# A change to a kernel

A Trainium2 kernel in Tile. Each change is traced through the code before it is run; then its result is given, and at the end why.

## The inputs

From the reference program:

~~~python
D_MODEL = 1024
BATCH = 1
SEQ = 256
DEPTH = 2
GRID_W = 64
CTX_LEN = 256
EPS = 1e-6
N_HEADS = 8
Q_LORA = 384
KV_LORA = 256
QK_NOPE = 64
QK_ROPE = 32
V_HEAD = 64
ROPE_BASE = 10000.0
Q_BLOCK = 128
ATTN_SCALE = (QK_NOPE + QK_ROPE) ** -0.5
HY_WIDTH = 512
HY_EMB = 17
HY_FILTER_HIDDEN = 64
HY_DECAY_MIN = -math.log(1e-2) / 1.5
HY_DECAY_MAX = -math.log(1e-2) / 0.3
D_FF = 2816
N_EXPERTS = 8
TOP_K = 2
N_DENSE = (DEPTH + 1) // 2
N_MOE = DEPTH // 2
KV_START = Q_LORA
HY_START = KV_START + KV_LORA + QK_ROPE
GATE_START = HY_START + 3 * HY_WIDTH
IN_COLS = GATE_START + 2 * D_MODEL
kernel_name = 'hybrid_mla_hyena_moe_dit_trunk'
~~~

The reference program's inputs, by name, type and shape:

~~~text
x: float32 [1, 256, 1024]
c: float32 [1, 1024]
ctx: float32 [1, 256, 1024]
c_ctx: float32 [1024]
w_mod: float32 [2, 1024, 6144]
b_mod: float32 [2, 6144]
norm1_g: float32 [2, 1024]
norm2_g: float32 [2, 1024]
w_in: float32 [2, 1024, 4256]
q_norm_g: float32 [2, 384]
kv_norm_g: float32 [2, 256]
w_uq: float32 [2, 384, 768]
w_uk: float32 [2, 256, 512]
w_uv: float32 [2, 256, 512]
hy_short_w: float32 [2, 3, 1536]
hy_short_b: float32 [2, 1536]
hy_w1: float32 [2, 17, 64]
hy_b1: float32 [2, 64]
hy_w2: float32 [2, 64, 64]
hy_b2: float32 [2, 64]
hy_w3: float32 [2, 64, 1024]
hy_freq: float32 [2, 64]
hy_decay: float32 [2, 2, 512]
hy_bias: float32 [2, 512]
w_br_attn: float32 [2, 512, 1024]
w_br_hy: float32 [2, 512, 1024]
w_out: float32 [2, 1024, 1024]
ffn_w_gate: float32 [1, 1024, 2816]
ffn_w_up: float32 [1, 1024, 2816]
ffn_w_down: float32 [1, 2816, 1024]
moe_router: float32 [1, 1024, 8]
moe_w_gate: float32 [1, 8, 1024, 2816]
moe_w_up: float32 [1, 8, 1024, 2816]
moe_w_down: float32 [1, 8, 2816, 1024]
final_g: float32 [1024]
~~~

## The kernel

This version passes the check below. Parts that the changes do not touch are left out, as marked.

~~~python
import math
from contextlib import ExitStack
import numpy as np
import concourse.bass as bass
import concourse.tile as tile
from concourse import mybir
F32 = mybir.dt.float32
F32R = mybir.dt.float32r
I32 = mybir.dt.int32
BF16 = mybir.dt.bfloat16
AF = mybir.ActivationFunctionType
OP = mybir.AluOpType
AX = mybir.AxisListType.X
D = 1024
DFF = 2816
NE = 8
EPS = 1e-6
SCALE = 96 ** -0.5
KV0, HY0, GT0 = 384, 672, 2208
MAGIC = 12582912.0
TWO_PI = 2.0 * math.pi
C1 = 6.28125
C2 = float(np.float32(np.int64((TWO_PI - C1) * 2 ** 21) / 2.0 ** 21))
C3 = TWO_PI - C1 - C2
PI_LO = 3.1415925
N_SLOT = 17
AHEAD = 2, 3
V_N1, V_N2, V_QN, V_KN, V_SB, V_HB, V_F1, V_F2, V_FR, V_SW, V_BM, V_COLS = 0, 8, 16, 19, 21, 33, 37, 38, 39, 40, 76, 124
def shape_constants():
# ... lines 30 to 36 left out
    col = np.tile(np.arange(64, dtype=np.float32), 4)
    ang = np.concatenate([r[:, None] * inv_freq, col[:, None] * inv_freq], -1).astype(np.float64)
    cos, sin = np.cos(ang), np.sin(ang)
    cc = np.concatenate([cos, cos], 1)
    ss = np.concatenate([-sin, sin], 1)
    one, z32 = np.ones((64, 512)), np.zeros((32, 256))
    rot = np.concatenate([np.concatenate([cc.T, np.ones((32, 256))], 1), np.concatenate([ss.T, z32], 1)], 0)
    qrope = np.stack([np.concatenate([one, rot], 0), np.concatenate([rot, one], 0)], 1)
    krope = np.concatenate([cc, ss], 1).reshape(2, 128, 64).transpose(1, 0, 2)
    f32 = np.float32
    tt = np.linspace(0.0, 1.0, n, dtype=f32)[:, None]
# ... lines 48 to 53 left out
    rev = np.broadcast_to(np.tile(8 - np.arange(8), 2), (128, 16))
# ... lines 55 to 58 left out
    def __init__(self, h, l, slot=None):
        self.h, self.l, self.slot = h, l, slot
class Stream:
    def __init__(self, nc, specs, raws, bufs, gone=None, raw_gone=None):
        self.nc, self.specs, self.raws, self.bufs, self.gone, self.raw_gone = nc, specs, raws, list(bufs), gone, raw_gone
        self.made, self.used, self.dead, self.ready, self.retired, self.fetched = 0, 0, 0, {}, [], []
    def fetch(self):
        raw = self.raws()
        for lo, hi, src, shape in self.specs[self.made + len(self.fetched)][2]:
            dst = raw[:, lo:hi]
            if shape:
                dst = dst.rearrange("p (a b) -> p a b", a=shape)
            self.nc.sync.dma_start(out=dst, in_=src)
        self.fetched.append(raw)
    def make(self):
# ... lines 74 to 91 left out
    def take(self, key, held=0):
# ... lines 93 to 106 left out
    def retire(self, buf):
        if buf in self.bufs:
            self.bufs.remove(buf)
            self.gone(buf)
        else:
            self.retired.append(buf)
def trunk(ctx, tc, T, out, dump=None, stop=None):
    nc = tc.nc
    dump = dump or (lambda *a: None)
    consts = ctx.enter_context(tc.tile_pool(name="consts", bufs=1))
    slots = ctx.enter_context(tc.tile_pool(name="slots", bufs=1))
    small = ctx.enter_context(tc.tile_pool(name="small", bufs=1))
    psum = ctx.enter_context(tc.tile_pool(name="psum", bufs=1, space=bass.MemoryType.PSUM))
    act, dve, pool, pe = nc.scalar, nc.vector, nc.gpsimd, nc.tensor
    uid = [0]
    def nm(s):
        uid[0] += 1
        return f"{s}_{uid[0]}"
    banks, held = list(range(8)), set()
    def PS(hold=None):
        k = next(b for b in banks if b not in held)
        banks.remove(k)
        banks.append(k)
        if hold is not None:
            held.add(k)
            hold.append(k)
        return psum.tile([128, 512], F32, name=nm("ps"), tag=f"bank{k}")
    def release(hold):
        held.difference_update(hold)
        for k in hold:
            banks.remove(k)
            banks.append(k)
        hold.clear()
    free = list(range(N_SLOT))
    class Slot:
        def __init__(self, k, t):
            self.k, self.t = k, t
    def slot(dtype, shape=None, name="s"):
        k = free.pop(0)
        t = slots.tile([128] + list(shape or [2048]), dtype, name=nm(name), tag=f"slot{k}")
        return Slot(k, t)
    def drop(*ss):
        for s in ss:
            free.append(s.k)
    def tmp(tag, shape, dtype=F32, bufs=2):
        return small.tile([128] + list(shape), dtype, name=nm(tag), tag=tag, bufs=bufs)
    def f(ap):
        return ap.bitcast(F32)
    def mm(o, l, r, a, b):
        pe.matmul(o, l, r, start=a, stop=b)
    def mm3(o, lh, ll, rh, rl, a, b):
        pe.matmul(o, lh, rh, start=a, stop=False)
        pe.matmul(o, lh, rl, start=False, stop=False)
        pe.matmul(o, ll, rh, start=False, stop=b)
    def copy(i, o, src):
        if i % 2:
            dve.tensor_copy(o, src)
        else:
            act.activation(o, src, AF.Copy)
    def split(*parts):
        for h, _, src in parts:
            act.activation(h, src, AF.Copy)
        for h, l, src in parts:
            dve.tensor_tensor(l, src, f(h), OP.subtract)
    def row_bcast(t, off, n):
        return bass.AP(tensor=t.tensor, offset=t.offset + off, ap=[[0, 128], [1, n]])
    def wap(w, r0, nk, c0, ncol):
        return w[r0:r0 + nk * 128, c0:c0 + ncol].rearrange("(k p) c -> p k c", p=128)
    misc = consts.tile([128, 288], F32, name="misc")[:, 0:274]
    act.dma_start(out=misc, in_=T["k_misc"][:, 0:274])
    ident, krope = misc[:, 0:128], misc[:, 128:256].rearrange("p (a b) -> p a b", a=2)
    rev, negt = misc[:, 256:272], misc[:, 272:274]
    ones_r = consts.tile([128, 128], F32R, name="ones_r")
# ... lines 180 to 183 left out
    ones_b = consts.tile([128, 1], BF16, name="ones_b")
    dve.tensor_copy(ones_b, t[:, 0:1])
    mhalf = consts.tile([128, 4], F32, name="mhalf")
    dve.memset(mhalf, -0.5)
    condT = consts.tile([128, 8, 2], F32, name="condT")
    vecs = consts.tile([128, 2, V_COLS], F32, name="vecs")
    modA = {}
    invS = [consts.tile([128, 4], F32, name=f"invS{l}") for l in range(2)]
    def setup_vectors():
        cond = tmp("t2", [512], bufs=3)
        nc.sync.dma_start(out=cond[0:8, 0:128], in_=T["c"].rearrange("a (k p) -> (a k) p", p=128))
        nc.sync.dma_start(out=cond[8:16, 0:128], in_=T["c_ctx"].rearrange("(k p) -> k p", p=128))
        act.activation(cond[0:16, 128:256], cond[0:16, 0:128], AF.Silu)
        p = PS()
        pe.transpose(p[:, 0:16], cond[0:16, 128:256], ident[0:16, 0:16])
        dve.tensor_copy(condT.rearrange("p k c -> p c k"), p[:, 0:16].rearrange("p (c k) -> p c k", c=2))
# ... lines 200 to 220 left out
        def fin():
            for part, rows, n in loaded:
                p = PS()
                pe.transpose(p[:, 0:n], rows[0:n, 0:128], ident[0:n, 0:n])
                a = 0
                for col, _, k in part:
                    dve.tensor_copy(vecs[:, :, col:col + k], p[:, a:a + 2 * k].rearrange("p (l k) -> p l k", l=2))
                    a += 2 * k
        return starts, fin
    def vcol(l, a, n=1):
        return vecs[:, l, a:a + n]
    consts.tile([128, 24], F32, name="fill")
    raw_t = consts.tile([128, 4, 1024], F32, name="raw")
    hl_t = [consts.tile([128, 2, 1024], F32R, name=f"hl{i}") for i in range(3)]
    ri = [0]
    def raw_next():
        ri[0] += 1
        return raw_t[:, (ri[0] - 1) % 4, :]
    def qk_parts(h, raw, l):
        res = []
        rq = raw[:, 0:576].rearrange("p (k e c) -> p k e c", k=3, e=2)
        hq, lq = (t[:, 0:768].rearrange("p (k e c) -> p k e c", k=3, e=2) for t in (h, l))
        for e, segs in ((0, ((0, 96, 0), (96, 16, 80), (112, 16, 64))),
                        (1, ((0, 32, 64), (32, 16, 80), (48, 16, 64), (64, 64, 0)))):
            for d, n, s in segs:
                res.append((hq[:, :, e, d:d + n], rq[:, :, e, s:s + n], lq[:, :, e, d:d + n]))
        res.append((h[:, 768:1024], raw[:, 576:832], l[:, 768:1024]))
        return res
# ... lines 249 to 254 left out
        def hy(c):
            specs.append((("hy", l, c), 1024, [(0, 1024, wap(w, 0, 8, HY0 + c * 128, 128), 8)], None))
        def qk(p):
            specs.append((("qk", l, p), 1024,
                          [(0, 576, wap(T["w_uq"][l], 0, 3, p * 192, 192), 3),
                           (576, 832, wap(T["w_uk"][l], 0, 2, p * 128, 128), 2)], qk_parts))
# ... lines 261 to 289 left out
    def lend(n):
        bufs = []
        for _ in range(n):
            sl = slot(F32R, [2, 1024], "lent")
            bufs.append(Buf(sl.t[:, 0], sl.t[:, 1], sl))
        ws.bufs.extend(bufs)
        def back():
            for buf in bufs:
                ws.retire(buf)
        return back
    def set_mod(key, sc, sh):
        neg = consts.tile([128, 8], F32, name="neg_%d_%d_%d" % key)
        dve.tensor_scalar(neg, sh, -1.0, None, OP.mult)
        modA[key] = (sc, sh, neg)
    def mod_first(loads, norms, done):
# ... lines 305 to 309 left out
        sel = consts.tile([128, 2, 2], F32, name="sel")
        dve.memset(sel, 0.0)
        for c in range(2):
            dve.memset(sel[:, c, c:c + 1], 1.0)
        acc = slot(F32, [2, 1024], "acc")
        cols = [[consts.tile([128, 8], F32, name=f"{n}_0_{c}") for n in ("sc1", "sh1", "neg1")] for c in range(2)]
        for c, (sc, sh, neg) in enumerate(cols):
            modA[1, 0, c] = (sc, sh, neg)
        loaded = [slot(F32, [2, 1024], "mod") for kc in range(8)]
        for q in range(2):
            for kc in range(8):
                src = w[kc * 128:(kc + 1) * 128, 0:2 * D].rearrange("p (i c) -> p i c", i=2)
                nc.sync.dma_start(out=loaded[kc].t[:, :, q * 512:(q + 1) * 512], in_=src[:, :, q * 512:(q + 1) * 512])
                loads(q, kc)
        for q in range(2):
            cs = slice(q * 512, (q + 1) * 512)
            p = PS(hold)
            mm(p, ones_r, zero_r, True, False)
            for kc in range(8):
                sh, sc = [loaded[kc].t[:, i, cs] for i in range(2)]
                mm(p[0:2, :], condT[:, kc, :], sc, False, False)
                if kc < (5, 3)[q]:
                    for c in range(2):
                        a = acc.t[:, c, cs]
                        if kc == 0:
                            dve.tensor_scalar(a, sh, condT[:, kc, c:c + 1], None, OP.mult)
                        else:
                            dve.scalar_tensor_tensor(a, sh, condT[:, kc, c:c + 1], a, OP.mult, OP.add)
                        if kc == (5, 3)[q] - 1:
                            mm(p[64:66, :], sel[:, c, :], a, False, False)
                else:
                    mm(p[64:66, :], condT[:, kc, :], sh, False, False)
                norms(q, kc)
            mm(p, ones_r, zero_r, False, True)
            rows = tmp("P", [512], bufs=6)
            for k in range(2):
# ... lines 346 to 349 left out
            p = p.rearrange("p (j i r) -> p i r j", j=4, i=2)
            k = slice(q * 4, q * 4 + 4)
            for c, (sc, sh, neg) in enumerate(cols):
                b1, b2 = vcol(0, V_BM + 8 + q * 4, 4), vcol(0, V_BM + q * 4, 4)
# ... lines 354 to 358 left out
        release(hold)
        drop(*loaded, acc)
    def mod_task(l, kind, ncond, finish):
        acc = []
        def step(kc):
            if kc == 0:
                acc.append(slot(F32, [2, 1024], "acc"))
            raw = raw_next()
            nc.sync.dma_start(out=raw, in_=T["w_mod"][l][kc * 128:(kc + 1) * 128, kind * D:(kind + 1) * D])
            for c in range(ncond):
                a = acc[0].t[:, c, :]
                if kc == 0:
                    dve.tensor_scalar(a, raw, condT[:, kc, c:c + 1], None, OP.mult)
                else:
                    dve.scalar_tensor_tensor(a, raw, condT[:, kc, c:c + 1], a, OP.mult, OP.add)
# ... lines 374 to 376 left out
        def last():
            finish(acc[0])
            drop(acc[0])
        last.defer = True
        return steps + [last]
    def defer(fn):
        fn.defer = True
        bg.insert(0, fn)
    def fin_feature(l, kind, ncond, dst, then=None):
        def go(acc):
            parts = []
            for c in range(ncond):
                a, part = acc.t[:, c, :], [tmp("P", [1024], BF16, bufs=6) for i in range(3)]
                act.activation(part[0], a, AF.Copy)
                dve.tensor_tensor(a, a, part[0], OP.subtract)
                act.activation(part[1], a, AF.Copy)
                dve.tensor_tensor(part[2], a, part[1], OP.subtract)
                parts.append(part)
            defer(lambda: end(parts))
        def end(parts):
            p = PS()
            for c, part in enumerate(parts):
                for j in range(8):
                    for i in range(3):
                        mm(p[:, c * 8 + j:c * 8 + j + 1], part[i][:, j * 128:(j + 1) * 128], ones_b, i == 0, i == 2)
            for c in range(ncond):
                dve.tensor_tensor(dst(c), p[:, c * 8:c * 8 + 8], vcol(l, V_BM + kind * 8, 8), OP.add)
            if then:
                then()
        return go
    bc = {}
    def fin_bcast(l, kind, ncond, key, half=0):
        def go(acc):
            if key not in bc:
                bc[key] = slot(F32, [2, 1024], "bc")
            s = bc[key]
            for c in range(ncond):
                d = s.t[:, c + half, :]
                pool.dma_start(out=d, in_=row_bcast(T["b_mod"], l * 6 * D + kind * D, D))
            sps = [slot(F32R, [2, 1024], "bsp") for c in range(ncond)]
            for c in range(ncond):
                split((sps[c].t[:, 0], sps[c].t[:, 1], acc.t[:, c, :]))
            defer(lambda: end(s, sps))
        def end(s, sps):
            for c, sp in enumerate(sps):
                d = s.t[:, c + half, :]
                for hh in range(2):
                    p = PS()
                    cc = slice(hh * 512, (hh + 1) * 512)
                    mm(p, ones_r, sp.t[:, 0, cc], True, False)
                    mm(p, ones_r, sp.t[:, 1, cc], False, True)
                    dve.tensor_tensor(d[:, cc], p, d[:, cc], OP.add)
                drop(sp)
            done.add((key, half))
        return go
    bg, done = [], set()
    def run_bg(budget):
        first = True
        while bg and budget > 0 and (first or not getattr(bg[0], "defer", False)):
            fn = bg.pop(0)
            budget -= getattr(fn, "cost", 1)
            first = False
            fn()
    def run_bg_to(*key):
        while key not in done:
            bg.pop(0)()
    def flush_bg():
        while bg:
            bg.pop(0)()
    def mod_cols(l, kind, ncond):
        return [consts.tile([128, 8], F32, name=f"mod{kind}_{l}_{c}") for c in range(ncond)]
    def queue_norm_mods(l, which, ncond):
        ksh, ksc, vrow = (0, 1, V_N1) if which == 1 else (3, 4, V_N2)
        sh, sc = mod_cols(l, ksh, ncond), mod_cols(l, ksc, ncond)
        bg.extend(mod_task(l, ksh, ncond, fin_feature(l, ksh, ncond, lambda c: sh[c])))
        def then():
            for c in range(ncond):
                dve.scalar_tensor_tensor(sc[c], sc[c], 1.0, vcol(l, vrow, 8), OP.add, OP.mult)
                set_mod((which, l, c), sc[c], sh[c])
        bg.extend(mod_task(l, ksc, ncond, fin_feature(l, ksc, ncond, lambda c: sc[c], then)))
    def rstd_of(ss, n, width):
        dve.tensor_scalar(ss, ss, 1.0 / width, EPS, OP.mult, OP.add)
        pool.tensor_tensor(ss, ss, mhalf[:, 0:n], OP.pow)
    class Norm:
        def __init__(self, src, b0, parts):
            self.src, self.c0, self.parts = src, b0 * 128, parts
            self.sq = tmp("sq", [2, 4], bufs=3)
            self.ss = tmp("ss", [4], bufs=4)
            self.xn = self.nT = None
        def squares(self, i, k):
            n = D // self.parts
            junk = tmp("P", [512], bufs=6)
            act.activation(junk[:, :n], self.src[:, i, k * n:(k + 1) * n], AF.Square, accum_out=self.sq[:, i, k:k + 1])
        def rstd(self, i):
            v = self.ss[:, i:i + 1]
            dve.tensor_reduce(v, self.sq[:, i, 0:self.parts], axis=AX, op=OP.add)
            rstd_of(v, 1, D)
        def scale(self, i):
            if self.xn is None:
                self.xn = slot(F32, [2, 1024], "xn")
            self.rstd(i)
            dve.tensor_scalar(self.xn.t[:, i, :], self.src[:, i, :], self.ss[:, i:i + 1], None, OP.mult)
        def transpose(self, q):
            p = PS()
            p3 = p.rearrange("p (j t) -> p j t", j=2)
            for j in range(2):
                c = (q * 2 + j) * 128
                for i in range(2):
                    pe.transpose(p3[:, j, i * 128:(i + 1) * 128], self.xn.t[:, i, c:c + 128], ident)
            if q == 3:
                drop(self.xn)
            return p3
        def keep(self):
            ps = [self.transpose(q) for q in range(4)]
            self.nT = slot(F32, [8, 256], "nT")
            for q in range(4):
                copy(q, self.nT.t[:, 2 * q:2 * q + 2, :], ps[q])
        def evac(self, q, src, ab, hTh, hTl):
# ... lines 495 to 497 left out
            for j in range(2):
                a1, b1, _ = cols[j]
                act.activation(part[j][0], src[:, j, :], AF.Identity, bias=b1, scale=a1)
            a1, b1, _ = cols[0]
            dve.tensor_scalar(t[:, 0, :], src[:, 0, :], a1, b1, OP.mult, OP.add)
            dve.tensor_tensor(part[0][1], t[:, 0, :], f(part[0][0]), OP.subtract)
            a1, _, n1 = cols[1]
            act.activation(t[:, 1, :], f(part[1][0]), AF.Identity, bias=n1)
            dve.scalar_tensor_tensor(part[1][1], src[:, 1, :], a1, t[:, 1, :], OP.mult, OP.subtract)
        def finish(self, ab, hTh, hTl):
            ps = [self.transpose(q) for q in range(4)]
            for q in range(4):
                self.evac(q, ps[q], ab, hTh, hTl)
    def hT_views(hTh, hTl):
        return (lambda kc: hTh[kc // 4].t[:, kc % 4, :]), (lambda kc: hTl[kc // 4].t[:, kc % 4, :])
    def load_dft(name, q=pool, now=True):
        raw = slot(F32, [2, 512], "dft")
        q.dma_start(out=raw.t, in_=T[name].rearrange("(k p) c -> p k c", p=128))
        return split_dft(raw) if now else raw
    def split_dft(raw):
        s = slot(F32R, [2, 2, 512], "dfts")
        split((s.t[:, 0], s.t[:, 1], raw.t))
        drop(raw)
        return s
    def filter_steps(l, state, q):
        P = {}
        def s0():
            small_w = slot(F32, [2048], "fw")
            P["w"] = small_w
            w = small_w.t
            q.dma_start(out=w[0:17, 0:64], in_=T["hy_w1"][l])
            q.dma_start(out=w[0:64, 64:128], in_=T["hy_w2"][l])
            q.dma_start(out=w[0:17, 128:384], in_=T["k_feat"])
            q.dma_start(out=w[0:64, 1024:2048], in_=T["hy_w3"][l])
            dec = slot(F32, [2, 1024], "dec")
            P["dec"] = dec
            q.dma_start(out=dec.t[:, 0, :], in_=row_bcast(T["hy_decay"], l * 1024, 1024))
            P["F"] = load_dft("k_fwd", q, False)
        def sine(p, b, o):
            v = vecs[0:64, l]
            x, k = tmp("t2", [512], bufs=3), tmp("t2", [512], bufs=3)
            x, k = x[0:64, 0:256], k[0:64, 0:256]
            dve.tensor_scalar(x, p[0:64, 0:256], v[:, b:b + 1], v[:, V_FR:V_FR + 1], OP.add, OP.mult)
            dve.tensor_scalar(k, x, 1.0 / TWO_PI, MAGIC, OP.mult, OP.add)
            dve.tensor_scalar(k, k, MAGIC, None, OP.subtract)
            for c in (C1, C2, C3):
                dve.scalar_tensor_tensor(x, k, -c, x, OP.mult, OP.add)
            dve.tensor_scalar(x, x, PI_LO, -PI_LO, OP.min, OP.max)
            act.activation(o, x, AF.Sin)
        def s1():
            w = P["w"].t
            p = PS()
            mm(p[0:64, 0:256], w[0:17, 0:64], w[0:17, 128:384], True, True)
            sine(p, V_F1, w[0:64, 384:640])
        def s2():
            w = P["w"].t
            p = PS()
            mm(p[0:64, 0:256], w[0:64, 64:128], w[0:64, 384:640], True, True)
            sine(p, V_F2, w[0:64, 640:896])
            dec = P["dec"].t[:, 0, :]
            E = P["E"] = slot(F32, [2, 1024], "E")
            act.activation(dec, dec, AF.Abs)
            for tb in range(2):
                act.activation(E.t[:, tb, :], dec, AF.Exp, scale=negt[:, tb:tb + 1])
            drop(P["dec"])
        def s3():
            w, E = P["w"].t, P["E"]
            h = slot(F32, [2, 2, 512], "h")
            P["h"] = h
            for tb in range(2):
                for d in range(2):
                    p = PS()
                    mm(p, w[0:64, 640 + tb * 128:768 + tb * 128], w[0:64, 1024 + d * 512:1536 + d * 512], True, True)
                    dve.tensor_tensor(h.t[:, tb, d, :], p, E.t[:, tb, d * 512:(d + 1) * 512], OP.mult)
            dve.memset(h.t[0:1, 0, 1, :], 0.0)
            drop(E, P["w"])
        def s4():
            h = P["h"].t
            ab = slot(F32, [2, 2, 512], "habs")
            act.activation(ab.t, h, AF.Abs)
            pool.tensor_tensor(ab.t[:, 0], ab.t[:, 0], ab.t[:, 1], OP.add)
            pool.tensor_tensor(ab.t[:, 0, 0], ab.t[:, 0, 0], ab.t[:, 0, 1], OP.add)
# ... lines 580 to 588 left out
        def s5():
# ... lines 590 to 595 left out
            K = slot(F32, [2, 2, 512], "K")
            hs, ls = P["AB"]
            F = P["F"].t
            for cs in range(2):
                for kb in range(2):
                    p = PS()
                    c0 = cs * 256 + kb * 128
                    for tb in range(2):
                        mm3(p, F[:, 0, tb, c0:c0 + 128], F[:, 1, tb, c0:c0 + 128],
                            hs.t[:, cs, tb, :], ls.t[:, cs, tb, :], tb == 0, tb == 1)
                    act.activation(K.t[:, cs, kb, :], p, AF.Copy)
            drop(hs, ls, P["F"])
            state["K"] = K
# ... lines 609 to 611 left out
        def __init__(self, n, name):
            if n == 512:
                self.s = [slot(F32R, [4, 512], name) for _ in range(2)]
                self.h, self.l = self.s[0].t, self.s[1].t
            else:
                self.s = [slot(F32R, [2, 4, 256], name)]
                self.h, self.l = self.s[0].t[:, 0], self.s[0].t[:, 1]
    def mixer(l, hTh, hTl, state, hooks, fsteps, in_q=None):
        N = 512 if l == 0 else 256
        NS = N // 256
        H, L = hT_views(hTh, hTl)
# ... lines 623 to 641 left out
        def norm_cols(ps, hold, nb, width):
            ss = tmp("ss", [4], bufs=4)
            for tb in range(nb):
                junk = tmp("t2", [512], bufs=3)
                act.activation(junk[:, :width], ps[tb][:, :width], AF.Square, accum_out=ss[:, tb:tb + 1])
            rstd_of(ss[:, 0:nb], nb, width)
            res = []
            for tb in range(nb):
                t = tmp("P", [512], bufs=6)
                dve.tensor_scalar(t[:, :width], ps[tb][:, :width], ss[:, tb:tb + 1], None, OP.mult)
                res.append(t)
            release(hold)
            return res
        def to_T(toks, nb, nk, gain, dst):
            for kc in range(nk):
                p = PS()
                for tb in range(nb):
                    pe.transpose(p[:, tb * 128:(tb + 1) * 128], toks[tb][:, kc * 128:(kc + 1) * 128], ident)
                h, lo = dst(kc)
                g = vcol(l, gain + kc)
                act.activation(h, p[:, :nb * 128], AF.Copy, scale=g)
                dve.scalar_tensor_tensor(lo, p[:, :nb * 128], g, f(h), OP.mult, OP.subtract)
        cq_tok = None
# ... lines 665 to 682 left out
        def kv_T():
            p = PS()
            for tb in range(4):
                pe.transpose(p[:, tb * 128:(tb + 1) * 128], krp[:, tb].rearrange("p a b -> p (a b)"), ident)
            for k in kt:
                split(*[(k.t[r, e, 0, :], k.t[r, e, 1, :], p[r, :]) for e, r in ((0, slice(64, 128)), (1, slice(0, 64)))])
            to_T(ckv_tok, 4, 2, V_KN, lambda kc: (ckv.t[:, 0, kc, :], ckv.t[:, 1, kc, :]))
        if l == 0:
# ... lines 691 to 699 left out
        def proj_block(key, n):
            wh, wl = (t.rearrange("p (k c) -> p k c", k=8) for t in ws.take(key))
            p = PS()
            for kc in range(8):
                mm3(p[:, :n], wh[:, kc], wl[:, kc], H(kc)[:, :n], L(kc)[:, :n], kc == 0, kc == 7)
            return p
        def short_conv(p, c, u):
            p3 = p[:, :N].rearrange("p (s t) -> p s t", s=NS)
            u3 = u.rearrange("p (s t) -> p s t", s=NS)
            for k in (0, 2):
                act.activation(pads[k // 2][:, :NS, 1:257], p3, AF.Copy, scale=vcol(l, V_SW + 12 * k + c))
            act.activation(u, p[:, :N], AF.Identity, bias=vcol(l, V_SB + c), scale=vcol(l, V_SW + 12 + c))
            for k in (0, 2):
                pool.tensor_tensor(u3, u3, pads[k // 2][:, :NS, k:k + 256], OP.add)
        def unit(c):
            p = proj_block(("hy", l, c), N)
            if c >= 8:
                short_conv(p, c, x0[0].t[:, c - 8, :N])
                return
            u = tmp("u", [512], bufs=2)
            short_conv(p, c, u[:, :N])
            if c < 4:
                vbuf[c] = u
            else:
                pool.tensor_tensor(zv[:, c - 4, :N], vbuf.pop(c - 4)[:, :N], u[:, :N], OP.mult)
        units = [0, 4, 1, 5, 2, 6, 3, 7, 8, 9, 10, 11]
        def next_unit():
            if units:
                unit(units.pop(0))
# ... lines 729 to 736 left out
        K = state["K"]
# ... lines 738 to 754 left out
        def qpart(pr):
            c = pr % 2 * 256 if l else 0
            return qt.t[:, :, :, c:c + N]
        def proj_pair(pr):
# ... lines 759 to 763 left out
            for kc in range(2):
                mm3(p, wkh[:, kc], wkl[:, kc], ckv.t[:, 0, kc, :], ckv.t[:, 1, kc, :], kc == 0, kc == 1)
            split(*[(k.t[r, e, 0, :], k.t[r, e, 1, :], p[r, :]) for e, r in ((0, slice(0, 64)), (1, slice(64, 128)))])
            parts = []
            for e in range(2):
# ... lines 769 to 776 left out
        def scores(h):
# ... lines 778 to 780 left out
            st = tmp("st", [3, 4], bufs=3)
            groups = [(PS(), slice(0, 512), [0]), (PS(), slice(0, 512), [1])]
            if l == 0:
                groups.append((PS(), slice(256, 512), [2, 3]))
            for p, ks, blks in groups:
                n = 512 // len(blks)
# ... lines 787 to 793 left out
            for p, ks, blks in groups:
                n, b0, nb = 512 // len(blks), blks[0], len(blks)
                P = tmp("P", [512], bufs=6)
                for i, b in enumerate(blks):
                    act.activation(P[:, i * n:(i + 1) * n], p[:, i * n:(i + 1) * n], AF.Exp, bias=st[:, 0, b:b + 1],
                                   scale=SCALE, accum_out=st[:, 1, b:b + 1])
                dve.reciprocal(st[:, 2, b0:b0 + nb], st[:, 1, b0:b0 + nb])
                for i, b in enumerate(blks):
# ... lines 802 to 823 left out
        def values(h):
            pr, e = divmod(h, 2)
            pth, ptl = pt[h % len(pt)]
            po = PS()
            c = slice(pr * 128, (pr + 1) * 128)
            for kb in range(4):
                mm3(po[:, 0:256], vt[0].t[:, kb, c], vt[1].t[:, kb, c], pth[:, kb, :], ptl[:, kb, :], kb == 0, kb == 3)
            if l == 0:
                for k in range(2):
                    mm3(po[:, 256:512], vt[0].t[:, 2 + k, c], vt[1].t[:, 2 + k, c], ptc[0][:, k], ptc[1][:, k], k == 0, k == 1)
            r = slice(e * 64, e * 64 + 64)
            split((oT.h[r, pr, :], oT.l[r, pr, :], po[r, :N]))
        if l == 0:
            ptc = [x[:, 3, :].rearrange("p (k q) -> p k q", k=2) for x in (cq.h, cq.l)]
        pairs = {}
        def gate(n, j):
            p = proj_block((n, l, j), N)
            if l == 0:
                g = tmp("P", [512], bufs=6)
            elif n == "ga":
                pairs[j] = tmp("P", [2, 256], bufs=6)
                g = pairs[j][:, 0]
            else:
                g = pairs.pop(j)[:, 1]
            act.activation(g[:, :N], p[:, :N], AF.Sigmoid)
            return g
        def z_T():
            for b in range(N // 128):
                p = PS()
                for j in range(4):
                    pe.transpose(p[:, j * 128:(j + 1) * 128], zv[:, j, b * 128:(b + 1) * 128], ident)
                split((zt[0][:, b, :], zt[1][:, b, :], p))
# ... lines 856 to 863 left out
        for h in range(8):
# ... lines 865 to 873 left out
            if h == 6:
# ... lines 875 to 877 left out
                else:
                    drop(*cq.s)
                Fraw = load_dft("k_fwd", pool, False)
            if h == 7:
                Fd = split_dft(Fraw)
# ... lines 883 to 898 left out
        dump(f"z{l}", z)
        Graw = load_dft("k_inv", pool, False)
        between = ([[], ["ga0"], ["gh0"], ["ga1", "gh1"]], [["ga0"], ["gh0", "ga1", "gh1", "ga2", "gh2"]])[l]
        early = {}
        Y = []
        for s in range(NS):
            yh, yl = slot(F32R, [2, 2, 512], "Yh"), slot(F32R, [2, 2, 512], "Yl")
            Y.append((yh, yl))
            for kb in range(2):
                zs = []
# ... lines 909 to 915 left out
                for cs, op in ((0, OP.subtract), (1, OP.add)):
# ... lines 917 to 919 left out
                    pool.tensor_tensor(t1, t1, t2, op)
                    split((yh.t[:, cs, kb, :], yl.t[:, cs, kb, :], t1))
                if s == 0 and kb == 0:
                    Gd = split_dft(Graw)
# ... lines 924 to 959 left out
    def out_proj(l, MH, ML, res, g, done, tail, ready=None):
        nb = 4 if l == 0 else 2
        def piece(cb, i, held=0):
            return [t.rearrange("p (k c) -> p k c", k=4) for t in ws.take(("out", l, cb, i), held)]
        def mms(p, tb, i, w):
            t = slice(tb * 128, (tb + 1) * 128)
            for kk in range(4):
                kc = i * 4 + kk
                mm3(p[:, 0:256], MH(kc)[:, t], ML(kc)[:, t], w[0][:, kk], w[1][:, kk], kc == 0, kc == 7)
        def finish(tb, cb, p):
            c = slice(cb * 256, (cb + 1) * 256)
            add_res(res(tb)[:, c], p[:, 0:256], g(tb)[:, c])
            done(tb, cb)
# ... lines 973 to 989 left out
    def add_res(x, p, g):
        t = tmp("t2", [512], bufs=3)
        n = p.shape[1]
        dve.tensor_tensor(t[:, :n], p, g, OP.mult)
        dve.tensor_tensor(x, x, t[:, :n], OP.add)
    setup_vectors()
    starts, rows0 = setup_rows()
    consts.tile([128, 56], F32, name="end")
    pads.extend(consts.tile([128, 2, 258], F32, name=f"pad{i}") for i in range(2))
    for t in pads:
        dve.memset(t[:, :, 0:258:257], 0.0)
    def load_tok(name, q):
        s = slot(F32, [2, 1024], name)
        src = T[name][0] if len(T[name].shape) == 3 else T[name]
        q.dma_start(out=s.t, in_=src.rearrange("(b p) d -> p b d", p=128))
        return s
    def alloc_hT():
        return [slot(F32R, [4, 512], "hTh") for _ in range(2)], [slot(F32R, [4, 512], "hTl") for _ in range(2)]
    fst = {}
    fsteps = filter_steps(0, fst, nc.sync)
    toks, norms = [], []
    hT = []
    def loads(q, kc):
        if starts:
            dst, src = starts.pop(0)
            nc.sync.dma_start(out=dst, in_=src)
        if q == 0 and kc == 1:
            toks.append(load_tok("ctx", nc.sync))
            norms.append(Norm(toks[1].t, 2, 2))
        if q == 0 and kc == 7:
            while starts:
                loads(0, 0)
            ws.fetch()
            ws.fetch()
# ... lines 1024 to 1036 left out
    def half(q):
        for k in (2 * q, 2 * q + 1):
            for n, c in zip(norms, range(2)):
                n.evac(k, n.nT.t[:, 2 * k:2 * k + 2, :], modA[1, 0, c], *hT)
            if k < 3:
                ws.make()
    toks.append(load_tok("x", nc.sync))
    norms.append(Norm(toks[0].t, 0, 2))
    mod_first(loads, norm_step, half)
    fsteps.pop(0)()
# ... lines 1047 to 1054 left out
    run_bg_to("g1", 0)
    xs, cs_ = load_tok("x", pool), load_tok("ctx", pool)
    g1 = bc.pop("g1")
    streams = (xs, cs_)
    norms = [Norm(xs.t, 0, 4), Norm(cs_.t, 2, 4)]
    nl, ncx = norms
    take_back = []
# ... lines 1062 to 1078 left out
    drop(g1, *mT[0].s, *mT[1].s)
    dump("x1_0", xs)
    dump("ctx1_0", cs_)
    if stop == "x1_0":
        return
    H, L = hT_views(hTh, hTl)
# ... lines 1085 to 1089 left out
    def fin_both(kind):
        def go(acc):
            fin_bcast(1, kind, 1, "n", kind - 3)(acc)
            fin_feature(1, kind, 1, lambda c: n2[kind])(acc)
        return go
    for k in (3, 4):
        bg.extend(mod_task(1, k, 1, fin_both(k)))
    asl = [slot(F32, [4, 512], "a")]
    def piece(n, j, held=0):
        return [t.rearrange("p (k c) -> p k c", k=8) for t in ws.take((n, j), held)]
    def mms(p, w, cols):
        for kc in range(8):
            mm3(p[:, cols], w[0][:, kc], w[1][:, kc], H(kc)[:, cols], L(kc)[:, cols], kc == 0, kc == 7)
    def swiglu(j, ps):
        t = tmp("P", [512], bufs=6)
        act.activation(t, ps[0], AF.Silu)
        dve.tensor_tensor(asl[j // 4].t[:, j % 4, :], t, ps[1], OP.mult)
    hold, early = [], []
    for j in range(2):
        ps = [PS(hold), PS(hold)]
        w = [piece(n, j, 2 * j + i) for i, n in enumerate(("gate", "up"))]
        for p, wi in zip(ps, w):
            mms(p, wi, slice(0, 256))
        early.append((ps, w))
        if j == 0:
            ncx.finish(modA[2, 0, 1], hTh, hTl)
    for j, (ps, w) in enumerate(early):
        for p, wi in zip(ps, w):
            mms(p, wi, slice(256, 512))
        swiglu(j, ps)
    release(hold)
    take_back.pop()()
    asl.extend(slot(F32, [4, 512], "a") for _ in range(5))
    for j in range(2, 22):
        ps = [PS(), PS()]
        for p, n in zip(ps, ("gate", "up")):
            mms(p, piece(n, j), slice(0, 512))
        swiglu(j, ps)
        if j < 21:
# ... lines 1129 to 1136 left out
    def a_parts(blk):
        return sps[blk % 3 if blk < 21 else 3].t
    def next_a():
        blk = asplit[0]
        asplit[0] += 1
        for kk in range(2 * (blk < 22)):
            j, sp = (2 * blk + kk) % 22, a_parts(blk)[:, kk]
            split((sp[:, 0], sp[:, 1], asl[j // 4].t[:, j % 4, :]))
        if blk in range(12, 22, 2) or blk == 21:
            drop(asl[blk // 2 - 6 if blk < 21 else 5])
    def piece(hh, j, held=0):
        w = [t.rearrange("p (k c) -> p k c", k=2) for t in ws.take(("down", hh, j), held)]
        next_a()
        return w
    def mms(ps, hh, j, w, tb):
        t = slice(tb * 128, (tb + 1) * 128)
        for kk in range(2):
            sp = a_parts(11 * hh + j)[:, kk]
            mm3(ps[tb], sp[:, 0, t], sp[:, 1, t], w[0][:, kk], w[1][:, kk], j == 0 and kk == 0, j == 10 and kk == 1)
    def finish(ps, hh, tb):
        c = slice(hh * 512, (hh + 1) * 512)
        add_res(streams[tb // 2].t[:, tb % 2, c], ps[tb], g2.t[:, tb // 2, c])
        norms[tb // 2].squares(tb % 2, hh)
    next_a()
    next_a()
    norms = nl, ncx = Norm(xs.t, 0, 2), Norm(cs_.t, 2, 2)
    for hh in range(2):
        hold = []
# ... lines 1165 to 1192 left out
    take_back.pop()()
    dump("x2_0", xs)
    dump("ctx2_0", cs_)
    if stop == "x2_0":
        return
    def ctx_norm():
        ncx.finish(modA[1, 1, 1], hTh, hTl)
        drop(cs_)
    gg, nn = bc["g"], bc["n"]
    rt = consts.tile([128, 2, 8, 8], F32, name="rt")
    brow = consts.tile([128, 8], F32, name="brow")
# ... lines 1204 to 1221 left out
    def moe_stream():
        res = []
        def halves(h, raw, l):
            return [(h[:, c:c + 1024], raw[:, c:c + 1024], l[:, c:c + 1024]) for c in (0, 1024)]
        for e in range(NE):
            for blk, (c0, width, nk) in enumerate(blocks):
                for n in ("gate", "up"):
                    for k0 in range(0, 8, nk):
                        res.append(((n, e, blk, k0), 2048,
                                    [(0, 2048, wap(T["moe_w_" + n][0][e], k0 * 128, nk, c0, width), nk)], None))
            for fb in range(11):
                res.append((("down", e, fb), 2048, [(0, 2048, wap(T["moe_w_down"][0][e], fb * 256, 2, 0, 1024), 2)], None))
        res[-1] = (("down", NE - 1, 10), 2048, [(k * 1024, k * 1024 + 1024, T["moe_w_down"][0][NE - 1, 2560 + k * 128:2688 + k * 128], None)
                                                for k in range(2)], halves)
        def raw_gone(raw):
            if wanted[0] and id(raw) in lent_raw:
                wanted[0] -= 1
                drop(lent_raw.pop(id(raw)))
            else:
                raws.append(raw)
        return Stream(nc, res, lambda: raws.pop(0), [Buf(*hl) for hl in zip(hls[0::2], hls[1::2])], None, raw_gone)
# ... lines 1243 to 1252 left out
    last_raw = raws.pop()
    nrm = Norm(xs.t, 0, 4)
    hold = []
    lgp = [PS(hold), PS(hold)]
    later = []
    route = consts.tile([128, 10, 16], F32, name="route")
    lg, eq, oh1, oh2, lg2, comb, mask, rank, rank2, tt = (route[:, i, :].rearrange("p (b e) -> p b e", b=2) for i in range(10))
    def logits(tb, cb):
        p = PS()
        for j in range(2):
            kc = cb * 2 + j
            pe.transpose(p[:, j * 128:(j + 1) * 128], xs.t[:, tb, kc * 128:(kc + 1) * 128], ident)
        v = xTr.t[:, cb * 2:cb * 2 + 2, tb * 128:(tb + 1) * 128]
        act.activation(v, p[:, 0:256].rearrange("p (j t) -> p j t", j=2), AF.Copy)
        later.append(lambda: logits2(tb, cb, v))
    def logits2(tb, cb, v):
        for j in range(2):
            kc = cb * 2 + j
            mm(lgp[tb][:, 0:8], v[:, j, :], rt[:, 1, kc, :], kc == 0, kc == 7)
    def done1(tb, cb):
        for fn in [later.pop(0) for _ in range(len(later))]:
            fn()
        c = slice(cb * 256, (cb + 1) * 256)
        nrm.squares(tb, cb)
        dve.tensor_tensor(xA.t[:, tb, c], xs.t[:, tb, c], nn.t[:, 1, c], OP.mult)
        later.append(lambda: logits(tb, cb))
        if cb in (1, 2) and tb == 0:
# ... lines 1280 to 1282 left out
        if cb == 3:
            nrm.rstd(tb)
    def ready():
        rest = [t.rearrange("p a b -> p (a b)") for t in hl_t]
        rest.insert(0, rest.pop(hl_bufs.index(ws.bufs[0])))
        hls.extend(rest)
        wm.bufs.append(Buf(hls[4], hls[5]))
        wm.make()
    out_proj(1, MH, ML, lambda b: xs.t[:, b, :], lambda b: gg.t[:, 0, :], done1, 1, ready)
    while later:
        later.pop(0)()
# ... lines 1294 to 1300 left out
    pool.dma_start(out=pads[0][:, 0, 0:256], in_=T["k_misc"][:, 274:530])
    pool.tensor_copy(upper_b, upper)
    pool.tensor_copy(ones_bb, ones)
    pool.dma_start(out=gg.t[:, 0, :], in_=row_bcast(T["final_g"], 0, D))
    dump("x1_1", xs)
    if stop == "x1_1":
        return
    h2 = [slot(F32R, [2, 1024], "h2") for _ in range(2)]
    for i in range(2):
        v = xA.t[:, i, :]
        dve.scalar_tensor_tensor(v, xA.t[:, i, :], nrm.ss[:, i:i + 1], nn.t[:, 0, :], OP.mult, OP.add)
        act.activation(h2[0].t[:, i, :], v, AF.Copy)
        for k in range(4):
            c = slice(k * 256, (k + 1) * 256)
            pool.tensor_tensor(h2[1].t[:, i, c], v[:, c], f(h2[0].t[:, i, c]), OP.subtract)
        dve.scalar_tensor_tensor(lg[:, i, :], lgp[i][:, 0:8], nrm.ss[:, i:i + 1], brow, OP.mult, OP.add)
    release(hold)
    drop(xA, xTr, nn)
    sm = consts.tile([128, 8, 2], F32, name="sm")
    m1, r1, m2, r2, dd, w1, w2 = (sm[:, i, :] for i in range(7))
    rev3 = rev.rearrange("p (b e) -> p b e", b=2)
    def b8(v):
        return v.unsqueeze(2).to_broadcast([128, 2, 8])
    for src, m, r, o in ((lg, m1, r1, oh1), (lg2, m2, r2, oh2)):
        dve.reduce_max(m, src, axis=AX)
        dve.tensor_tensor(eq, src, b8(m), OP.is_equal)
        dve.tensor_tensor(eq, eq, rev3, OP.mult)
        dve.reduce_max(r, eq, axis=AX)
        dve.tensor_tensor(o, rev3, b8(r), OP.is_equal)
        if src is lg:
            dve.scalar_tensor_tensor(lg2, oh1, -3e38, lg, OP.mult, OP.add)
    mask_b = consts.tile([128, 2, 8], BF16, name="mask_b")
    dve.tensor_tensor(mask_b, oh1, oh2, OP.add)
    dve.tensor_tensor(mask, oh1, oh2, OP.add)
    p = PS()
    mm(p[:, 0:8], upper_b, mask_b[:, 0, :], True, True)
    mm(p[:, 8:16], upper_b, mask_b[:, 1, :], True, False)
    mm(p[:, 8:16], ones_bb, mask_b[:, 0, :], False, True)
    mm(p[:, 16:24], ones_bb, mask_b[:, 0, :], True, False)
    mm(p[:, 16:24], ones_bb, mask_b[:, 1, :], False, True)
    dve.tensor_copy(rank, p[:, 0:16].rearrange("p (b e) -> p b e", b=2))
    mx = consts.tile([128, 1], F32, name="mx")
    dve.reduce_max(mx, p[:, 16:24], axis=AX)
    cnt = consts.tile([128, 1], I32, name="cnt")
    def weights():
        dve.tensor_copy(cnt, mx)
        dve.tensor_scalar(rank2, rank, 128.0, None, OP.subtract)
        dve.tensor_tensor(dd, m2, m1, OP.subtract)
        act.activation(dd, dd, AF.Exp)
        dve.tensor_scalar(w1, dd, 1.0, None, OP.add)
        dve.reciprocal(w1, w1)
        dve.tensor_tensor(w2, dd, w1, OP.mult)
        dve.tensor_tensor(comb, oh1, b8(w1), OP.mult)
        dve.tensor_tensor(tt, oh2, b8(w2), OP.mult)
        dve.tensor_tensor(comb, comb, tt, OP.add)
    dump("rank", rank)
    if stop == "rank":
        return
    xT = [slot(F32R, [8, 256], "xT") for _ in range(2)]
    aT, yh = [], []
    def moe_pass(rk, wm, after_gather=None):
        def AT(fc):
            return aT[fc // 8].t[:, 0, fc % 8, :], aT[fc // 8].t[:, 1, fc % 8, :]
        def AT2(blk, n):
            return [aT[blk // 2].t[:, i, blk % 2 * 4:blk % 2 * 4 + n, :] for i in range(2)]
        sel, PTs, wslot, last = {}, {}, {}, []
        def select(pr):
            t = tmp("P", [2, 2, 128], F32R, bufs=6)
            for b in range(2):
                for e in range(2):
                    k = pr * 2 + e
                    dve.tensor_scalar(t[:, b, e, :], iota, rk[:, b, k:k + 1], mask[:, b, k:k + 1], OP.is_equal, OP.mult)
            sel[pr] = t
        def gather(pr):
            t = sel[pr]
            for q in range(4):
                for x in range(2):
                    p = PS()
                    for j in range(2):
                        kc = q * 2 + j
                        for b in range(2):
                            mm(p[:, j * 256:(j + 1) * 256], h2[x].t[:, b, kc * 128:(kc + 1) * 128],
                               t[:, b].rearrange("p e s -> p (e s)"), b == 0, b == 1)
                    dst = xT[x].t[:, q * 2:q * 2 + 2, :].rearrange("p k s -> p (k s)")
                    if pr == 0 and x:
                        last[:] = [dve.tensor_copy(dst, p).ins]
                    else:
                        act.activation(dst, p, AF.Copy)
            pt_t = tmp("P", [2, 256], F32R, bufs=6)
            p = PS()
            for e in range(2):
                for b in range(2):
                    pe.transpose(p[:, e * 256 + b * 128:e * 256 + (b + 1) * 128], f(t[:, b, e, :]), ident)
            act.activation(pt_t, p.rearrange("p (e s) -> p e s", e=2), AF.Copy)
            PTs[pr] = pt_t
        def slot_weights(pr):
            t = sel[pr]
            p = PS()
            ws_t = tmp("wsl", [2], bufs=2)
            for e in range(2):
                for b in range(2):
                    mm(p[:, e:e + 1], f(t[:, b, e, :]), comb[:, b, pr * 2 + e:pr * 2 + e + 1], b == 0, b == 1)
            dve.tensor_copy(ws_t, p[:, 0:2])
            wslot[pr] = ws_t
        def residual():
            ident_r = tmp("P", [128], F32R, bufs=6)
            dve.tensor_copy(ident_r, ident)
            parts = [t.t.rearrange("p k s -> p (k s)").rearrange("p (b d) -> p b d", b=2) for t in xT]
            split((*parts, xs.t))
            for b in range(2):
                for hh in range(2):
                    for t in parts:
                        mm(acc[b][hh], ident_r, t[:, b, hh * 512:(hh + 1) * 512], False, False)
        pend = []
        def flush(keep=0):
            while len(pend) > keep:
                pend.pop(0)()
        def scatter(e):
            pr, ei = divmod(e, 2)
            PT = PTs[pr]
            def go():
                for b in range(2):
                    for hh in range(2):
                        c = slice(hh * 512, (hh + 1) * 512)
                        for k in range(2):
                            mm(acc[b][hh], PT[:, ei, b * 128:(b + 1) * 128], yh[0].t[:, k, c], e == 0 and k == 0, e == NE - 1 and k == 1)
            return go
        def act_T(blk, a, n):
            def go():
                p = PS()
                for j in range(n):
                    pe.transpose(p[:, j * 128:(j + 1) * 128], a[:, j * 128:(j + 1) * 128], ident)
                split((*AT2(blk, n), p[:, 0:n * 128].rearrange("p (j s) -> p j s", j=n)))
            return go
        select(0)
        gather(0)
        if after_gather:
            after_gather()
            with tc.issue_after(last[0]):
                wm.bufs.append(Buf(hls[6], hls[7]))
                wm.make()
            wm.fetch()
        for e in range(NE):
            pr, ei = divmod(e, 2)
            if ei == 1 and pr < 3:
                select(pr + 1)
            s = slice(ei * 128, (ei + 1) * 128)
            for blk, (_, width, nk) in enumerate(blocks):
                ps = []
                for n in ("gate", "up"):
                    ps.append(PS()[:, 0:width])
                    for k0 in range(0, 8, nk):
                        wh, wl = (t.rearrange("p (k c) -> p k c", k=nk) for t in wm.take((n, e, blk, k0)))
                        for k in range(nk):
                            kc = k0 + k
                            mm3(ps[-1], xT[0].t[:, kc, s], xT[1].t[:, kc, s], wh[:, k], wl[:, k], kc == 0, kc == 7)
                if len(aT) <= blk // 2:
                    aT.append(slot(F32R, [2, 8, 128], "aT"))
                if e == 0 and blk in (0, 2, 5):
                    wanted[0] += 1
                flush(1)
                if blk == 1 and ei == 0:
                    slot_weights(pr)
                t, a = tmp("u", [512], bufs=2)[:, 0:width], tmp("t2", [512], bufs=3)[:, 0:width]
                act.activation(t, ps[0], AF.Silu)
                dve.tensor_tensor(a, t, ps[1], OP.mult)
                pend.append(act_T(blk, a, width // 128))
            hold = []
            py = [PS(hold), PS(hold)]
            for fb in range(11):
                wh, wl = (t.rearrange("p (k c) -> p k c", k=2) for t in wm.take(("down", e, fb)))
                todo = []
                for kk in range(2):
                    ah, al = AT(fb * 2 + kk)
                    for hh in range(2):
                        c = slice(hh * 512, (hh + 1) * 512)
                        mm(py[hh], ah, wh[:, kk, c], fb == 0 and kk == 0, False)
                        mm(py[hh], al, wh[:, kk, c], False, False)
                        todo.append((py[hh], ah, wl[:, kk, c], False, fb == 10 and kk == 1))
                for args in todo:
                    mm(*args)
                flush(max(0, 1 - fb))
                if fb == 1 and ei == 1 and pr < 3:
                    gather(pr + 1)
                if fb == 3 and e == NE - 1:
                    residual()
            if not yh:
                yh.append(slot(F32R, [2, 1024], "yh"))
            wsl = wslot[pr][:, ei:ei + 1]
            for hh in range(2):
                c = slice(hh * 512, (hh + 1) * 512)
                v = tmp("u", [512], bufs=2)
                dve.scalar_tensor_tensor(v, py[hh], wsl, gg.t[:, 1, c], OP.mult, OP.mult)
                split((yh[0].t[:, 0, c], yh[0].t[:, 1, c], v))
            release(hold)
            pend.append(scatter(e))
        flush()
    acc = [[PS(hold) for _ in range(2)] for _ in range(2)]
    moe_pass(rank, wm, weights)
    big = nc.values_load(cnt[0:1, 0:1], min_val=0, max_val=256)
    with tc.If(big > 128):
        for b in range(2):
            for hh in range(2):
                dve.tensor_copy(xs.t[:, b, hh * 512:(hh + 1) * 512], acc[b][hh])
        moe_pass(rank2, moe_stream())
    drop(*xT, *aT, *yh, *h2)
    fo = slot(F32, [2, 1024], "fo")
    nrm = Norm(None, 0, 2)
    for b in range(2):
        for k in range(2):
            junk = tmp("P", [512], bufs=6)
            act.activation(junk, acc[b][k], AF.Square, accum_out=nrm.sq[:, b, k:k + 1])
        nrm.rstd(b)
    for b in range(2):
        for k in range(2):
            c = slice(k * 512, (k + 1) * 512)
            dve.scalar_tensor_tensor(fo.t[:, b, c], acc[b][k], nrm.ss[:, b:b + 1], gg.t[:, 0, c], OP.mult, OP.mult)
            nc.sync.dma_start(out=out[0, b * 128:(b + 1) * 128, c], in_=fo.t[:, b, c])
INS = ["x", "c", "ctx", "c_ctx", "w_mod", "b_mod", "norm1_g", "norm2_g", "w_in", "q_norm_g", "kv_norm_g", "w_uq", "w_uk",
       "w_uv", "hy_short_w", "hy_short_b", "hy_w1", "hy_b1", "hy_w2", "hy_b2", "hy_w3", "hy_freq", "hy_decay", "hy_bias",
       "w_br_attn", "w_br_hy", "w_out", "ffn_w_gate", "ffn_w_up", "ffn_w_down", "moe_router", "moe_w_gate", "moe_w_up",
       "moe_w_down", "final_g"]
def kernel(**inputs):
    import concourse.bacc as bacc
    from concourse.bass_utils import run_bass_kernel_spmd
    nc = bacc.Bacc("TRN2", target_bir_lowering=False, num_devices=1)
    arrays, T = {}, {}
    for name, a in [(n, np.ascontiguousarray(inputs[n])) for n in INS] + list(shape_constants().items()):
        arrays[f"in_{name}_dram"] = a
        T[name] = nc.dram_tensor(f"in_{name}_dram", a.shape, mybir.dt.from_np(a.dtype), kind="ExternalInput").ap()
    out = nc.dram_tensor("out_0_dram", (1, 256, 1024), F32, kind="ExternalOutput").ap()
    with tile.TileContext(nc) as tc:
        with ExitStack() as ctx:
            trunk(ctx, tc, T, out)
    r = run_bass_kernel_spmd(nc, [arrays], core_ids=[0])
    return r.results[0]["out_0_dram"]
~~~

## The check

Each version is built for the chip and then run in the instruction-level simulator with its race detector on. The run must end, and the outputs must be finite and agree with the reference within bounds. A version can fail by a data race, a semaphore race, a deadlock, NaN or inf, wrong values, a read of memory that it has not written, or a refusal by the build. The simulator fills memory that was never written with NaN and refuses most reads of bytes that still belong to an earlier tile. Tile gives a tile its slot at its first write; tiles of one tag take their slots in the order in which the code first writes them, while other ready work may be reordered; a deadlock over slots is found when the kernel is built.

## Change 1, to the kernel above

~~~diff
--- before.py
+++ after.py
@@ -1498,24 +1498,27 @@
     acc = [[PS(hold) for _ in range(2)] for _ in range(2)]
     moe_pass(rank, wm, weights)
     big = nc.values_load(cnt[0:1, 0:1], min_val=0, max_val=256)
-    with tc.If(big > 128):
+    fo = xs
+    nrm = Norm(None, 0, 2)
+    def last_norm():
+        for b in range(2):
+            for k in range(2):
+                c = slice(k * 512, (k + 1) * 512)
+                act.activation(fo.t[:, b, c], acc[b][k], AF.Square, accum_out=nrm.sq[:, b, k:k + 1])
+            nrm.rstd(b)
+        for b in range(2):
+            for k in range(2):
+                c = slice(k * 512, (k + 1) * 512)
+                dve.scalar_tensor_tensor(fo.t[:, b, c], acc[b][k], nrm.ss[:, b:b + 1], gg.t[:, 0, c], OP.mult, OP.mult)
+                nc.sync.dma_start(out=out[0, b * 128:(b + 1) * 128, c], in_=fo.t[:, b, c])
+    with tc.If(big > 128, preferred_fallthrough_block=False) as more:
         for b in range(2):
             for hh in range(2):
                 dve.tensor_copy(xs.t[:, b, hh * 512:(hh + 1) * 512], acc[b][hh])
         moe_pass(rank2, moe_stream())
-    drop(*xT, *aT, *yh, *h2)
-    fo = slot(F32, [2, 1024], "fo")
-    nrm = Norm(None, 0, 2)
-    for b in range(2):
-        for k in range(2):
-            junk = tmp("P", [512], bufs=6)
-            act.activation(junk, acc[b][k], AF.Square, accum_out=nrm.sq[:, b, k:k + 1])
-        nrm.rstd(b)
-    for b in range(2):
-        for k in range(2):
-            c = slice(k * 512, (k + 1) * 512)
-            dve.scalar_tensor_tensor(fo.t[:, b, c], acc[b][k], nrm.ss[:, b:b + 1], gg.t[:, 0, c], OP.mult, OP.mult)
-            nc.sync.dma_start(out=out[0, b * 128:(b + 1) * 128, c], in_=fo.t[:, b, c])
+        last_norm()
+    with more.Else():
+        last_norm()
 INS = ["x", "c", "ctx", "c_ctx", "w_mod", "b_mod", "norm1_g", "norm2_g", "w_in", "q_norm_g", "kv_norm_g", "w_uq", "w_uk",
        "w_uv", "hy_short_w", "hy_short_b", "hy_w1", "hy_b1", "hy_w2", "hy_b2", "hy_w3", "hy_freq", "hy_decay", "hy_bias",
        "w_br_attn", "w_br_hy", "w_out", "ffn_w_gate", "ffn_w_up", "ffn_w_down", "moe_router", "moe_w_gate", "moe_w_up",
~~~

### Trace

1. The hunk, in diff order. `fo = xs` replaces `slot(F32, [2, 1024], "fo")`. `nrm = Norm(None, 0, 2)` moves ahead of the conditional, so its "sq" and "ss" tiles are requested there. `last_norm` gathers the final norm and sends its Square output to `fo.t[:, b, c]` instead of a "P" tile. `tc.If` gains `preferred_fallthrough_block=False` and the name `more`. The body ends with `last_norm()`, and an Else holds a second `last_norm()`. The `drop(...)` of xT, aT, yh and h2 goes. Memory touched: xs, the four banks of `acc`, sq, ss, mhalf, gg and `out`.

2. Names. `last_norm` reads `acc`, `gg`, `nrm`, `fo`, `out`. All are bound in `trunk` before the first call: `acc` by the line before `moe_pass(rank, wm, weights)`, `gg` by `gg, nn = bc["g"], bc["n"]`. `moe_pass` has its own local `hold`, so its `release(hold)` leaves the four banks of `acc` in `held`, and no `PS()` can hand those out in either pass.

3. Shape of fo. xs comes from `load_tok`, which makes `slot(F32, [2, 1024], name)`: [128, 2, 1024] in fp32, the same as the old fo. For (b, k) = (0,0), (0,1), (1,0), (1,1), c is 0:512, 512:1024, 0:512, 512:1024, so the four pieces cover xs once and each matches a [128, 512] bank of `acc`.

4. Is xs still alive? `streams = (xs, cs_)`; the printed code drops cs_ in `ctx_norm`, and no printed line drops xs. Pass one reads it in `residual()` through `split((*parts, xs.t))`, at fb == 3 of expert 7, so its slot must remain its own until then. Removing the `drop` only keeps numbers out of the Python list `free`; no later `slot()` needs one.

5. Does overwriting xs spoil the residual? On the Else path its last readers are the ScalarE copies and DVE subtractions of pass one's split. The Square writes by ScalarE come later in traced order, so Tile records write-after-read against the DVE subtraction. The values already went into xT and into acc by the matmuls with `ident_r`. The data needed afterwards is in PSUM, not in xs.

6. The taken path. The DVE copies acc to xs for all four (b, hh), then pass two starts. Its scatter for e = 0, k = 0 has start true and replaces acc; `residual()` of pass two at expert 7 adds xs back; expert 7's scatter is emitted by the last `flush()`. Only after that does `last_norm()` write xs. Sum and residual are complete before the Square reads acc, and Tile tracks the matmul-to-read dependency.

7. Square into xs, then the product into the same bytes. For b = 0, k = 0: ScalarE writes xs[:, 0, 0:512] and accumulates into sq[:, 0, 0]. Later the DVE writes acc * ss * g over it. Could the square land last? It is a write-after-write of one tile across two engines, which Tile orders. There is also a data chain: `rstd` on the DVE reads sq, GpSimd takes the power in ss, and the DVE product reads ss. The DMA reads after the product, by a tracked read-after-write, so squares cannot reach `out`.

8. Initialised reads. `self.parts` is 2, so `tensor_reduce` reads sq[:, i, 0:2], both written by the two activations for that b. ss[:, b:b+1] is written by that reduction before `rstd_of` scales it and the pool raises it in place. `Norm(None, ...)` never uses src here. Each branch writes every sq and ss byte it reads, whichever branch executes.

9. Legality. ScalarE reads PSUM fp32 and writes SBUF fp32. The DVE product has one tensor input from PSUM (acc), gg in SBUF and an SBUF [128,1] scalar; the Trainium skill's PSUM page limits the Vector engine to one PSUM tensor input, which holds. The pool operation touches ss and mhalf, both SBUF. The output DMA reads SBUF. The two SBUF inputs begin at partition 0.

10. Bank conflicts. ScalarE reads acc[0][1] while the DVE could want acc[0][0]: different banks. In one bank, ScalarE's Square and the DVE product are both reads, and the PSUM page of the Trainium skill says two engines reading one bank and quadrant collide. Here the product needs ss, which needs the squares of that b finished. For b = 1 squares against b = 0 products the banks differ, and same-bank pairs are serialized by Tile. The PE's last scatter precedes both by data dependency.

11. sq and ss, first written inside the If and written again in the Else. A tile gets its slot at the first write, which in traced order lies in the taken branch. If the branch is skipped, is the slot's earlier owner finished in the Else? sq has 3 buffers, ss 4. The earlier Norm tiles end with layer 1's `nrm`, whose ss the DVE reads for h2 and lg. Those come before rank, `mx` and `cnt` in the data chain, and the branch itself depends on `nc.values_load(cnt...)`. So every engine that branches has that reading behind it. The tile's release depends on all accessors, the Else's included, so it is not given up between the branches. `moe_pass` requests no sq or ss, so nothing rotates those tags meanwhile.

12. Control flow. `with more.Else():` directly follows its If, as required. Both branches write `out`, but exactly one executes; in each, four DMAs cover out[0, 0:256, 0:1024]. Work inside each block is scheduled as a unit and tail completion is Tile's. The Else adds no "P", "u" or "t2" tile, so it adds no slot pressure there, and the If loses the later "P" junk tiles. A slot cycle has no new edge. The Trainium skill does not say what `preferred_fallthrough_block` does; its name concerns layout of the branches, and the printed lines show no dependence of values on it.

13. Space falls: one slot request goes and no new tag appears.

14. Weighing. The left-out lines of out_proj and take are unchanged and do not decide this. The riskiest new access is the Else branch's write and read of sq and ss, whose slot is taken in the other branch; it is closed by the writes inside `last_norm` itself and by the branch's dependence on `cnt`. The overwrite of xs is closed by the tracked readers in `residual()`. No fault was found on either path; the forecast is a pass, with some doubt left on how the builder treats a tile first written in one branch and used in the other.

Verdict before the run: it passes the check (chance of passing: 82 in 100).

### Result

The version passed the check.

## Why change 1 passed

A near version deadlocked:

~~~text
DeadlockException: Deadlock detected!
Tile fo_1610_19924 (needed by I-19941, InstTensorScalarPtr from kernel.py::1514) is waiting for a slot of tag 'slot14' of pool 'slots' (bufs=1); all of that tag's slots are held by xT_950_9527.
If the tiles on a line above must be live at the same time, raise bufs= for their tag or give some of them another tag.
  line 1538, in kernel: with tile.TileContext(nc) as tc:
~~~

From that version to this one:

~~~diff
--- before.py
+++ after.py
@@ -1499,13 +1499,11 @@
     moe_pass(rank, wm, weights)
     big = nc.values_load(cnt[0:1, 0:1], min_val=0, max_val=256)
+    fo = xs
+    nrm = Norm(None, 0, 2)
     def last_norm():
-        taken = list(free)
-        drop(*xT, *aT, *yh, *h2)
-        fo = slot(F32, [2, 1024], "fo")
-        nrm = Norm(None, 0, 2)
         for b in range(2):
             for k in range(2):
-                junk = tmp("P", [512], bufs=6)
-                act.activation(junk, acc[b][k], AF.Square, accum_out=nrm.sq[:, b, k:k + 1])
+                c = slice(k * 512, (k + 1) * 512)
+                act.activation(fo.t[:, b, c], acc[b][k], AF.Square, accum_out=nrm.sq[:, b, k:k + 1])
             nrm.rstd(b)
         for b in range(2):
@@ -1514,5 +1512,4 @@
                 dve.scalar_tensor_tensor(fo.t[:, b, c], acc[b][k], nrm.ss[:, b:b + 1], gg.t[:, 0, c], OP.mult, OP.mult)
                 nc.sync.dma_start(out=out[0, b * 128:(b + 1) * 128, c], in_=fo.t[:, b, c])
-        free[:] = taken
     with tc.If(big > 128, preferred_fallthrough_block=False) as more:
         for b in range(2):
~~~

The easiest place to break was the output buffer of a norm that now runs inside each branch. `fo = xs` keeps it right. The existing tile has the needed [128, 2, 1024] fp32 shape, its last reading before the norm is `split((*parts, xs.t))` in `residual()`, and Square and the final product simply write over it, so `last_norm` makes no `slot()` request inside a branch.

The near version called `drop(*xT, *aT, *yh, *h2)` and `fo = slot(F32, [2, 1024], "fo")` within `last_norm`. Its message has `fo_1610_19924` waiting for `slot14`, held by `xT_950_9527`. `drop` appends xT first and `slot` pops the head, so the list was empty before the drop and fo could only get an xT slot. That xT is written before the conditional and used again by pass two inside the If. `drop` changes a Python list; it releases no tile.

Likely such a tile is not released while the branches that use it are being scheduled. The message does not name the branch or the withheld release. In the earlier passing kernel the same drop and slot request stood after the conditional, and that version passed.

The deciding rule comes from the message: a one-buffer tag cannot serve fo while xT holds it. sq and ss are still first written in a branch, but no printed line of `moe_pass` uses their earlier owners.

On a chip. No chip run of this version is shown, and a pass in the simulator leaves that open.

The trace in hindsight. The forecast was right. Steps 3 to 6 decided it: xs fits, stays alive and is overwritten only after `residual()`. Step 13 noted the vanished slot request but treated it as space, and "Space falls" is false: the old fo took one of the shared `slot{k}` tags, which other tiles still use, so the pool stays the same size. Step 12 closed the slot cycle without asking what a fresh fo inside a branch would wait for, which is where the near version failed. Step 11 is false in placing the h2 reading of ss before `cnt` in the data chain: only the reading for lg leads to `mask`, `mx` and `cnt`, while h2 feeds the gather. Step 12 is false in "the If loses the later "P" junk tiles": those four requests stood after the If, so the If lost none. The pass settles, for the build, the doubt that step 14 left about sq and ss first written in one branch and used in the other; the simulator bears only on the path it took. Step 12 left `preferred_fallthrough_block` open; the build accepted it. Whether the simulator's inputs took the If or the Else is not printed, so the other path's values are not shown by the run.

To carry over. When work after a conditional is moved into its branches, check each slot it requests there: if the slot's holder was made before the conditional and is used inside it, a Python-side `drop` does not free it, while reusing a tile that is already live needs no slot.
